# A change to a kernel

A Trainium2 kernel in raw Bass. Each change is traced through the code before it is run; then its result is given, and at the end why.

## The inputs

From the reference program:

~~~python
D_MODEL = 1024
BATCH = 1
SEQ = 1024
DEPTH = 1
MEM_LEN = 256
EPS = 1e-6
SB_HEADS = 16
SB_HEAD_DIM = 64
SB_WIDTH = SB_HEADS * SB_HEAD_DIM
SB_BLOCK = 128
SSD_EXPAND = 2
SSD_INNER = SSD_EXPAND * D_MODEL
SSD_HEAD_DIM = 64
SSD_HEADS = SSD_INNER // SSD_HEAD_DIM
SSD_GROUPS = 4
SSD_HEADS_PER_GROUP = SSD_HEADS // SSD_GROUPS
SSD_STATE = 128
SSD_CONV = 4
SSD_CHUNK = 128
SSD_CONV_DIM = SSD_INNER + 2 * SSD_GROUPS * SSD_STATE
MEM_HEADS = 4
MEM_HEAD_DIM = 256
MEM_WIDTH = MEM_HEADS * MEM_HEAD_DIM
N_BRANCHES = 3
D_FF = 4 * D_MODEL
IN_SIZES = (3 * SB_WIDTH, SSD_INNER, SSD_CONV_DIM, SSD_HEADS, MEM_WIDTH, N_BRANCHES * D_MODEL)
D_IN_PROJ = int(sum(IN_SIZES))
SPLIT_POINTS = tuple(int(v) for v in np.cumsum(IN_SIZES)[:-1])
kernel_name = "hybrid_gated_stickbreak_ssd_memxattn_block"
_drawn_inputs = setup_inputs
def setup_inputs(seed: int = 0) -> dict:
    key = jax.random.key(seed)
    ks = jax.random.split(key, 24)
    nrm = jax.random.normal
    f32 = jnp.float32
    def gain(k, n):
        return 1.0 + 0.05 * nrm(k, (DEPTH, n), f32)
    dt0 = jnp.exp(jax.random.uniform(ks[6], (DEPTH, SSD_HEADS), f32, minval=np.log(1e-3), maxval=np.log(1e-1)))
    dt_bias = dt0 + jnp.log(-jnp.expm1(-dt0))
    return {
        "x": nrm(ks[0], (BATCH, SEQ, D_MODEL), f32),
        "mem": nrm(ks[1], (BATCH, MEM_LEN, D_MODEL), f32),
        "norm_mix_pre": gain(ks[2], D_MODEL),
        "w_in": nrm(ks[3], (DEPTH, D_MODEL, D_IN_PROJ), f32) * D_MODEL ** -0.5,
        "conv_w": nrm(ks[4], (DEPTH, SSD_CONV, SSD_CONV_DIM), f32) * SSD_CONV ** -0.5,
        "conv_b": 0.02 * nrm(ks[5], (DEPTH, SSD_CONV_DIM), f32),
        "dt_bias": dt_bias,
        "a_log": jnp.log(jax.random.uniform(ks[7], (DEPTH, SSD_HEADS), f32, minval=1.0, maxval=16.0)),
        "d_skip": 1.0 + 0.1 * nrm(ks[8], (DEPTH, SSD_HEADS), f32),
        "ssd_norm": gain(ks[9], SSD_INNER),
        "norm_mem": gain(ks[10], D_MODEL),
        "w_mem_kv": nrm(ks[11], (DEPTH, D_MODEL, 2 * MEM_WIDTH), f32) * D_MODEL ** -0.5,
        "w_sb_out": nrm(ks[12], (DEPTH, SB_WIDTH, D_MODEL), f32) * SB_WIDTH ** -0.5,
        "w_ssd_out": nrm(ks[13], (DEPTH, SSD_INNER, D_MODEL), f32) * SSD_INNER ** -0.5,
        "w_mem_out": nrm(ks[14], (DEPTH, MEM_WIDTH, D_MODEL), f32) * MEM_WIDTH ** -0.5,
        "w_o": nrm(ks[15], (DEPTH, D_MODEL, D_MODEL), f32) * D_MODEL ** -0.5,
        "norm_mix_post": gain(ks[16], D_MODEL),
        "norm_mlp_pre": gain(ks[17], D_MODEL),
        "w_up": nrm(ks[18], (DEPTH, D_MODEL, D_FF), f32) * D_MODEL ** -0.5,
        "w_down": nrm(ks[19], (DEPTH, D_FF, D_MODEL), f32) * D_FF ** -0.5,
        "norm_mlp_post": gain(ks[20], D_MODEL),
    }
def setup_inputs(seed=0):
    import zlib
    import numpy as np
    out = dict(_drawn_inputs(seed))
    spreads = {}
    factors = {'conv_b': 16.615, 'norm_mem': 8.0, 'd_skip': 7.632, 'ssd_norm': 8.0}
    for name, (base, spread) in spreads.items():
        noise = np.random.default_rng([zlib.crc32(name.encode()), seed]).standard_normal(out[name].shape)
        drawn = base * np.exp(spread * noise) if base else spread * noise
        out[name] = __import__('jax').numpy.asarray(drawn.astype(out[name].dtype))
    for name, factor in factors.items():
        out[name] = (out[name] * factor).astype(out[name].dtype)
    return out
~~~

## The kernel

This version passes the check below. Parts that the changes do not touch are left out, as marked.

~~~python
from contextlib import ExitStack, contextmanager
from dataclasses import dataclass
from typing import Any
import concourse.bass as bass
from concourse import mybir
F32 = mybir.dt.float32
F32R = mybir.dt.float32r
ALU = mybir.AluOpType
ACT = mybir.ActivationFunctionType
AX_X = mybir.AxisListType.X
P = 128
D = 1024
KB = D // P
S = 1024
TB = S // P
HALF = 512
M = 256
MB = M // P
EPS = 1e-6
SB_PAIRS = 8
SSD_HEADS, GROUPS, HPG = 32, 4, 8
GB = 4
MEM_HEADS = 4
MEM_SCALE = 256.0 ** -0.5
CONV = 4
# ... lines 26 to 31 stand in the diff
    with nc.cleanup_on_exit(), ExitStack() as ctx:
        yield ctx
# ... lines 34 to 59 left out
def split3(hi, lo):
    (ah, bh), (al, bl) = hi, lo
    return ((ah, bh), (ah, bl), (al, bh))
# ... lines 63 to 65 left out
        def sb(n, shape, dt=F32):
            return ctx.enter_context(nc.sbuf_tensor(f"{name}_{n}", shape, dt))
        def sem(n):
            return nc.alloc_semaphore(f"{name}_{n}")
        x_tile, u, square = sb("x", [P, 2, D]), sb("u", [P, 2, D]), sb("sq", [P, D])
        scaled = sb("scaled", [P, 2, D])
        sums, root, rstd = sb("sums", [P, 2]), sb("root", [P, 2]), sb("rstd", [P, 2])
# ... lines 73 to 75 left out
        loaded = [sem(f"loaded{s}") for s in range(2)]
# ... lines 77 to 82 left out
        block = ctx.enter_context(nc.Block())
# ... lines 84 to 145 left out
        self.raw = ctx.enter_context(nc.sbuf_tensor(f"{name}_w", [P, 2, D], F32))
        self.hi = ctx.enter_context(nc.sbuf_tensor(f"{name}_wh", [P, 2, KB, P], F32R))
        self.lo = ctx.enter_context(nc.sbuf_tensor(f"{name}_wl", [P, 2, KB, P], F32R))
        s = [nc.alloc_semaphore(f"{name}_{n}{i}") for n in ("loaded", "hi", "split", "used")
             for i in range(2)]
        self.loaded, self.hi_done, self.split, self.used = s[0:2], s[2:4], s[4:6], s[6:8]
# ... lines 152 to 175 left out
def front(nc, ctx, a, proj, qk, kv, decay, table, dt_out, xh, xl, consts):
    def sb(n, shape, dt=F32):
        return ctx.enter_context(nc.sbuf_tensor(f"fr_{n}", shape, dt))
    def sem(n):
        return nc.alloc_semaphore(f"fr_{n}")
    N_BLOCKS, N_QK, N_KV = Z0, V0, 2 * KB
    FIRST_KV = 5
    SLOTS = 3
# ... lines 184 to 189 left out
    w_hi, w_lo = sb("wh", [P, SLOTS, KB, P], F32R), sb("wl", [P, SLOTS, KB, P], F32R)
# ... lines 191 to 195 left out
    hi_tile, lo_tile = sb("hi", [P, 2, S], F32R), sb("lo", [P, 2, S], F32R)
    wd, wdh, wdl = sb("wd", [P, KB, 32]), sb("wdh", [P, KB, 32], F32R), sb("wdl", [P, KB, 32], F32R)
    bias_row, a_row = sb("bias", [P, 32]), sb("a", [P, 32])
    raw, capped, soft = (sb(n, [P, TB, 32]) for n in ("dtraw", "dtcap", "dtsoft"))
    ps = ctx.enter_context(nc.psum_tensor("fr_ps", [P, 2, S], F32))
# ... lines 201 to 208 left out
    da_out, sums = sb("da", [P, TB, SSD_HEADS]), sb("cs", [P, TB * SSD_HEADS])
# ... lines 210 to 216 left out
    w_loaded, w_rounded, w_split, w_used = (
        [sem(f"{n}{s}") for s in range(SLOTS)] for n in ("wld", "whi", "wsplit", "wused"))
# ... lines 219 to 228 left out
    def columns(t):
        return slice(t * P, (t + 1) * P)
    def by_block(flat):
        return flat.rearrange("p (k t) -> p k t", k=KB)
# ... lines 233 to 528 left out
def stick_breaking(nc, ctx, before, w_in, conv_w, conv_b, proj, qk, y, uh, ul, consts):
    def sb(n, shape, dt=F32):
        return ctx.enter_context(nc.sbuf_tensor(f"sb_{n}", shape, dt))
    def sem(n):
        return nc.alloc_semaphore(f"sb_{n}")
    TILES, V_BLOCKS, KV_BLOCKS = TB + MB, Z0 - V0, 2 * KB
    wth, wtl = sb("wth", [P, TB, HALF], F32R), sb("wtl", [P, TB, HALF], F32R)
    y_tile, out_tile, sigm = sb("y", [P, S]), sb("out", [P, 2, S]), sb("sigm", [P, S])
    beta = sb("beta", [P, 3, S])
    ring = Ring(nc, ctx, "sb", consts)
# ... lines 539 to 544 left out
    rest, padded = sb("rest", [P, 3, S + 1]), sb("padded", [P, CONV - 1 + S])
    ps_z = ctx.enter_context(nc.psum_tensor("sb_psz", [P, S], F32))
    ps_t = ctx.enter_context(nc.psum_tensor("sb_pst", [P, 2, HALF], F32))
# ... lines 548 to 551 left out
        sem(n) for n in ("scores", "beta", "keep", "scanned", "weighted"))
# ... lines 553 to 556 left out
    ps_g = ctx.enter_context(nc.psum_tensor("sb_psg", [P, 2, HALF], F32))
# ... lines 558 to 561 left out
    multiplied = [sem(f"multiplied{h}") for h in range(2)]
    conv_step, sigm_done, silu_done = sem("convstep"), sem("sigm"), sem("silu")
    g_stored = [sem(f"gstored{s}") for s in range(2)]
    STEPS = 2 * TB
    N = SB_PAIRS * STEPS
# ... lines 567 to 592 left out
    def ends(m, h):
        return event_of[m * 2 * PASSES + h * PASSES + PASSES - 1]
# ... lines 595 to 604 left out
        for half in range(2):
# ... lines 606 to 751 left out
        ps = ps_t[:, u % 2, 0:cnt * P].rearrange("p (j t) -> p j t", j=cnt)
# ... lines 753 to 847 left out
    def vector(dve):
# ... lines 849 to 894 left out
        for i in range(EVENTS):
# ... lines 896 to 902 left out
            for m in range(FILL):
# ... lines 904 to 910 left out
                for h in range(2):
                    if kind_of(m) == "z" and i == ends(m, h):
                        silu_of_gate(m, h)
# ... lines 914 to 920 stand in the diff
        def ps(n, shape):
            return ctx.enter_context(nc.psum_tensor(f"ssd_{n}", shape, F32))
        def sem(n):
            return nc.alloc_semaphore(f"ssd_{n}")
        R = HPG
        N = GROUPS * TB
        ring = Ring(nc, ctx, "sg", consts)
        out_tile = sb("out", [P, 2, S])
        w = sb("w", [P, 2, R, P])
        wh, wl = (sb(n, [P, 2, R, P], F32R) for n in ("wh", "wl"))
        a_row, e_pair = sb("arow", [P, 2, R, P]), sb("epair", [P, 4, GB, P])
# ... lines 932 to 934 left out
        off, sq = sb("off", [P, GB, P]), sb("sq", [P, GB, P])
        state, aged = sb("state", [P, R, 64]), sb("aged", [P, R, 64])
        sth, stl = sb("sth", [P, R * 64], F32R), sb("stl", [P, R * 64], F32R)
        bcT = sb("bcT", [P, 2, 2, P])
        bch, bcl = sb("bch", [P, 3, 2, P], F32R), sb("bcl", [P, 3, 2, P], F32R)
# ... lines 940 to 948 stand in the diff
        stored = [sem(f"stored{s}") for s in range(2)]
        bc_hi, bc_split, bc_turned, x_turned = (sem(n) for n in ("bchi", "bcsplit", "bcturned", "xturned"))
        shifted, decayed, cb_done = (sem(n) for n in ("shifted", "decayed", "cb"))
        w_done, w_hi, w_split = (sem(n) for n in ("wdone", "whi", "wsplit"))
        xd_done, xd_hi, xd_split = (sem(n) for n in ("xd", "xdhi", "xdsplit"))
        xe_done, xe_hi, xe_split = (sem(n) for n in ("xe", "xehi", "xesplit"))
        bt_hi, bt_split, skip_done = sem("bthi"), sem("btsplit"), sem("skip")
# ... lines 956 to 958 left out
# ... lines 959 to 964 stand in the diff
        def begins(m):
# ... lines 966 to 973 stand in the diff
# ... lines 974 to 976 left out
        def states(n):
            return sum(has_state(i) for i in range(n))
        block = ctx.enter_context(nc.Block())
        @block.sync
        def _(sp):
# ... lines 982 to 998 left out
            def load_e(n):
                for half in range(2):
                    src = decay[1, n:n + 1].rearrange("a (q h) l -> a q h l", h=2)[:, :, half]
                    sp.dma_start(e_pair[64 * half:64 * half + 64, n % 4],
                                 src.broadcast_to([64, GB, P])).then_inc(e_loaded[n % 4], 16)
            def load_gate(m):
# ... lines 1005 to 1015 stand in the diff
                dst = y[Y_SSD + g * GB:Y_SSD + (g + 1) * GB].rearrange("k p n -> p k n")[:, :, c * P:(c + 1) * P]
                sp.dma_start(dst, yT[:, n % 2]).then_inc(stored[n % 2], 16)
            def store_squares(n):
# ... lines 1019 to 1024 stand in the diff
            sp.dma_start(tables[:], table).then_inc(small_loaded, 16)
            sp.dma_start(drow[:], d_rows).then_inc(small_loaded, 16)
# ... lines 1027 to 1034 left out
            for n in range(N + 1):
                if n + 2 < N:
# ... lines 1037 to 1040 left out
                    sp.wait_ge(skip_done, n + 1)
# ... lines 1042 to 1054 stand in the diff
                    if n == ends(m, 1) // 2 + 1:
# ... lines 1056 to 1059 left out
                    load_e(n + 2)
# ... lines 1061 to 1066 stand in the diff
                sp.wait_ge(stored[s], 16 * N // 2)
                sp.wait_ge(g_stored[s], 16 * GATES // 2)
        @block.tensor
        def _(pe):
# ... lines 1071 to 1119 left out
            def project(slot):
                for x in range(slot * SLOT, (slot + 1) * SLOT):
                    m, h, k, j = x // (2 * PASSES), x // PASSES % 2, x % PASSES // 3, x % 3
                    s = m % 2
                    if k == 0 and j == 0:
                        if h == 0:
                            pe.wait_ge(ring.split[s], m // 2 + 1)
                        if m:
                            pe.wait_ge(half_out[h], m)
                    l, r = split3((ring.hi, uh), (ring.lo, ul))[j]
                    last = nc.tensor.matmul(ps_g[:, h], l[:, s, k], r[:, k, h * HALF:(h + 1) * HALF],
# ... lines 1131 to 1136 stand in the diff
                if n:
# ... lines 1138 to 1143 stand in the diff
                act.wait_ge(bc_loaded[n % 2], 32 * (n // 2 + 1))
# ... lines 1145 to 1148 left out
                nc.scalar.activation(bch[:, n % 3], bcT[:, n % 2], ACT.Copy).then_inc(bc_hi, 1)
            def round_gate(m):
                s = m % 2
                act.wait_ge(ring.loaded[s], 16 * (m // 2 + 1))
                if m >= 2:
                    act.wait_ge(ring.used[s], m // 2)
# ... lines 1155 to 1163 stand in the diff
                                act.wait_ge(half_done, m + 1)
                                if m >= 2:
                                    act.wait_ge(g_stored[m % 2], 16 * (m // 2))
                            nc.scalar.activation(out_tile[:, m % 2, h * HALF:(h + 1) * HALF], ps_g[:, h],
                                                 ACT.Copy).then_inc(half_out[h], 1)
                    if m >= 2 and ends(m - 2, 1) == slot:
                        round_gate(m)
            def decay_of(n):
# ... lines 1172 to 1178 left out
                last.then_inc(shifted, 1)
                act.wait_ge(shifted, n + 1)
                nc.scalar.activation(w[:, b], w[:, b], ACT.Exp, scale=-1.0).then_inc(decayed, 1)
            def square_of(n):
                act.wait_ge(y_done, n + 1)
# ... lines 1184 to 1189 stand in the diff
            round_gate(0)
            decay_of(0)
            round_gate(1)
            for n in range(N + 1):
                b = n % 2
                if n < N:
# ... lines 1196 to 1209 left out
                    if has_state(n):
                        act.wait_ge(xe_done, states(n + 1))
                        nc.scalar.activation(xeh[:, b], xe[:, b].rearrange(flat), ACT.Copy).then_inc(xe_hi, 1)
# ... lines 1213 to 1215 left out
                if n and has_state(n - 1):
                    act.wait_ge(state_done, states(n))
# ... lines 1218 to 1228 stand in the diff
                s, flat = m % 2, "p k n -> p (k n)"
                pool.wait_ge(ring.hi_done[s], m // 2 + 1)
# ... lines 1231 to 1237 stand in the diff
                pool.wait_ge(squared, n + 1)
                if n:
                    pool.wait_ge(sq_done, n)
                nc.gpsimd.tensor_tensor(part_sq[:], sq[:, 0:2], sq[:, 2:4], ALU.add).then_inc(folded, 1)
                pool.wait_ge(folded, n + 1)
                if n >= 2:
                    pool.wait_ge(sq_stored[n % 2], 16 * (n // 2))
                nc.gpsimd.tensor_tensor(sum_sq[:, n % 2], part_sq[:, 0], part_sq[:, 1], ALU.add).then_inc(sq_done, 1)
            rest_of_gate(0)
            pool.wait_ge(small_loaded, 32)
            for n in range(N + 1):
# ... lines 1249 to 1269 left out
                if n and has_state(n - 1) and has_off(n - 1):
                    go, co = (n - 1) // TB, (n - 1) % TB
                    pool.wait_ge(state_done, states(n - 1))
# ... lines 1273 to 1286 stand in the diff
            def rest_of_bc(n):
# ... lines 1288 to 1293 stand in the diff
                b, g, c = n % 2, n // TB, n % TB
                if n < N:
                    heads = slice(g * R, (g + 1) * R)
# ... lines 1297 to 1318 left out
                    dve.wait_ge(w_hi, n + 1)
                    nc.vector.tensor_tensor(wl[:, b], w[:, b], wh[:, b].bitcast(F32), ALU.subtract).then_inc(w_split, 1)
                    if n + 1 < N:
                        rest_of_bc(n + 1)
                    if has_state(n):
# ... lines 1324 to 1329 stand in the diff
                        dve.wait_ge(off_mm, offs(n))
# ... lines 1331 to 1345 left out
                    if has_state(m):
# ... lines 1347 to 1349 left out
                        if has_off(m):
                            dve.wait_ge(aged_done, sum(has_off(i) and has_state(i) for i in range(n)))
                            nc.vector.tensor_tensor(state[:], ps_s[:], aged[:], ALU.add).then_inc(state_done, 1)
                        else:
                            nc.vector.tensor_copy(state[:], ps_s[:]).then_inc(state_done, 1)
# ... lines 1355 to 1361 stand in the diff
    RAW, W_RAW, W_KEPT = 5, 2, 3
# ... lines 1363 to 1365 left out
    def sb(n, shape, dt=F32):
        return ctx.enter_context(nc.sbuf_tensor(f"mg_{n}", shape, dt))
    def sem(n):
        return nc.alloc_semaphore(f"mg_{n}")
    def ps_(n, shape):
        return ctx.enter_context(nc.psum_tensor(f"mg_{n}", shape, F32))
    raw = sb("raw", [P, RAW, S])
# ... lines 1373 to 1376 left out
    vh, vl = sb("vh", [P, MB, M], F32R), sb("vl", [P, MB, M], F32R)
    e, prob = sb("e", [P, M]), sb("prob", [P, M])
    pth, ptl = sb("pth", [P, MB, HALF], F32R), sb("ptl", [P, MB, HALF], F32R)
# ... lines 1380 to 1390 stand in the diff
    y_normed, y_hi, y_split, block_used = (sem(n) for n in ("ynormed", "yhi", "ysplit", "bused"))
    gate_loaded, gate_done = [sem(f"gld{s}") for s in range(2)], sem("gdone")
    multiplied, summed = sem("mult"), sem("summed")
    gain_loaded, ssq_loaded, g_summed, g_rooted, g_inverted = (
        sem(n) for n in ("gain", "ssqld", "gsum", "groot", "ginv"))
    q_loaded, q_hi, q_split, k_loaded, k_hi, k_split = (
        sem(n) for n in ("qld", "qhi", "qsplit", "kld", "khi", "ksplit"))
    v_loaded, v_turned, v_hi, v_split = (sem(n) for n in ("vld", "vturned", "vhi", "vsplit"))
    scores, topped, lessened, e_done, inverted, prob_done = (
# ... lines 1400 to 1405 stand in the diff
        return n // KB * PART + 3 if n % KB < 2 else 2 * n + 1
# ... lines 1407 to 1418 left out
    def y_slot(kk):
        k, begin = kk % KB, kk // KB * PART
# ... lines 1421 to 1432 stand in the diff
            sp.dma_start(raw[:, kk % RAW], y[kk]).then_inc(y_loaded[kk % RAW], 16)
        def load_gate(n):
            if n >= 2:
                if n - 2 < KB:
                    sp.wait_ge(multiplied, n - 1)
# ... lines 1438 to 1454 left out
        def load_v(h):
            if h:
                sp.wait_ge(v_turned, h)
            sp.dma_start(vT[:], kv[KB + h * DB:KB + (h + 1) * DB].rearrange("k p n -> p k n")).then_inc(v_loaded, 16)
        def store_memory(u, d):
# ... lines 1460 to 1481 stand in the diff
                    if slot == MA0 + PERIOD * (u + 1) + d + 1:
# ... lines 1483 to 1504 left out
    def gpsimd(pool):
# ... lines 1506 to 1550 stand in the diff
                    begin(m)
                last = passes(m, (2 * pair, 2 * pair + 1), range(2))
                if pair == KB // 2 - 1:
# ... lines 1554 to 1598 left out
        for slot in range(SLOTS):
# ... lines 1600 to 1610 left out
            for g in range(GROUPS):
# ... lines 1612 to 1617 stand in the diff
                n, h = slot // 2, slot % 2
# ... lines 1619 to 1623 left out
    def scalar(act, early):
# ... lines 1625 to 1639 stand in the diff
        def round_q(u):
# ... lines 1641 to 1643 left out
            nc.scalar.activation(qh[:], qT[:], ACT.Copy).then_inc(q_hi, 1)
# ... lines 1645 to 1668 left out
        def evacuate(u, d):
# ... lines 1670 to 1672 left out
            nc.scalar.activation(y_tile[:], ps_y[:], ACT.Copy).then_inc(y_out, 1)
        def take_root(g, half):
            act.wait_ge(g_summed, 2 * g + half + 1)
            if g >= 2:
# ... lines 1677 to 1683 stand in the diff
            for n in range(N):
# ... lines 1685 to 1712 left out
            early.rounds(act, slot)
# ... lines 1714 to 1726 stand in the diff
            dve.wait_ge(gate_done, n + 1)
            out = merged[:, n % KB] if n < KB else gate[:, n % 2]
            nc.vector.tensor_tensor(out, ps[:, n % 2], gate[:, n % 2], ALU.mult).then_inc(multiplied, 1)
        def invert_root(g, half):
            cols = slice(half * HALF, (half + 1) * HALF)
# ... lines 1732 to 1761 left out
        def rest_of_turned(u, j):
            c = u * STEPS + j
            dve.wait_ge(pt_hi, c + 1)
# ... lines 1765 to 1771 stand in the diff
# ... lines 1772 to 1808 left out
def mix_and_mlp(nc, ctx, merge, merged, w_o, x, mix_gain, mlp_gain, w_up, w_down, closing_gain, h, f_kept, dst, consts):
    def sem(n):
        return nc.alloc_semaphore(f"ff_{n}")
    T_SLOTS, RAW = 3, 3
    N_UP, PAIRS, Q = FF_CHUNKS * KB, FF_CHUNKS * KB // 2, KB // 2
    N_DOWN = 2 * N_UP
    N_ITEMS = N_UP + N_DOWN
    BACK, SUMS = 5, 4
    S1, S2, S3, A22, S4 = range(BACK)
    FIRST_COLS, LAST_COLS = slice(0, HALF), slice(HALF, S)
# ... lines 1819 to 1821 left out
    M_PIECES = [(t, ks) for ks in (FIRST, SECOND, THIRD) for t in range(2)] + [(t, slice(0, KB)) for t in range(2, TB)]
    M_AT = {(t, k): n for n, (t, ks) in enumerate(M_PIECES) for k in range(ks.start, ks.stop)}
# ... lines 1824 to 1833 stand in the diff
        return by_name
    with ExitStack() as plain_view:
        plain = layout(plain_view, "f_", F32)
    with ExitStack() as weights_view:
        weights = layout(weights_view, "o_", F32R)
# ... lines 1839 to 1845 stand in the diff
    wl = [row(weights["near"], Q + k) for k in range(Q)] + [row(weights["far"], Q + k) for k in range(Q)]
    near, far = kept["near"], kept["far"]
# ... lines 1848 to 1851 left out
    p1_kept = [plain["far"][:, 8], plain["far"][:, 9]]
    u2, u3 = plain["far"][:, 10], plain["far"][:, 11]
# ... lines 1854 to 1860 stand in the diff
    scaled, m_square = square[:, 0], square[:, 1]
    acc = ctx.enter_context(nc.psum_tensor("ff_ps", [P, 4, D], F32))
# ... lines 1863 to 1873 left out
    w_loaded, tile_loaded = [sem(f"wld{s}") for s in range(RAW)], [sem(f"tld{s}") for s in range(T_SLOTS)]
    o_hi, o_split, m_hi, m_split = (sem(n) for n in ("ohi", "osplit", "mhi", "msplit"))
    mixed, m_summed, m_rooted, m_inverted, m_scaled, h_added, h_stored = (
        sem(n) for n in ("mixed", "msummed", "mrooted", "minverted", "mscaled", "hadded", "hst"))
# ... lines 1878 to 1881 left out
        sem(n) for n in ("t1made", "t1hi", "t1split", "t2made", "t2hi", "t2split"))
# ... lines 1883 to 1888 left out
        sem(n) for n in ("p1copied", "u2", "u3", "u4", "c22", "c21", "c12"))
# ... lines 1890 to 1893 left out
        sem(n) for n in ("dnhi", "dnsplit", "fhi", "fsplit", "blockused", "partdone"))
    emptied, h_back = [sem(f"emptied{x}") for x in range(2)], sem("hback")
    summed, rooted, inverted, scaled_done, finished, last_added, stored = (
        sem(n) for n in ("summed", "rooted", "inverted", "scaled", "finished", "lastadded", "stored"))
    def columns(t):
        return slice(t * P, (t + 1) * P)
    def by_block(flat):
        return flat.rearrange("p (k t) -> p k t", k=KB)
# ... lines 1902 to 1909 left out
    def by_token(flat):
        return flat.rearrange("p (k t) -> p k t", k=Q)
# ... lines 1912 to 1929 stand in the diff
            for k in range(3, 6):
                load_w(sp, k)
# ... lines 1932 to 2742 left out
        block = ctx.enter_context(nc.Block())
# ... lines 2744 to 2755 left out
def layer(nc, a, out, scratch):
    proj, qk, y, kv, h = (scratch[n] for n in ("proj", "qk", "y", "kv", "h"))
    decay, table, squares = scratch["decay"], scratch["table"], scratch["squares"]
    with ExitStack() as ctx:
        def sb(c, n, shape, dt=F32):
            return c.enter_context(nc.sbuf_tensor(n, shape, dt))
        consts = {n: sb(ctx, n, [P, P]) for n in ("ident", "tri", "hidden", "ones")}
        small = sb(ctx, "small", [P, 32])
# ... lines 2764 to 2769 stand in the diff
                with ExitStack() as f:
                    first, signals = front(nc, f, a, proj, qk, kv, decay, table, dt, xh, xl, consts)
                stick, early_loads = stick_breaking(nc, begin, signals, a["w_in"], a["conv_w"], a["conv_b"], proj, qk, y,
                                                    xh, xl, consts)
                block = begin.enter_context(nc.Block())
# ... lines 2775 to 2790 left out
                @block.vector
# ... lines 2792 to 2802 stand in the diff
            @block.sync
# ... lines 2804 to 2826 left out
    w_in = x["w_in"][0]
# ... lines 2828 to 2830 left out
    def columns(v):
        return np.ascontiguousarray(v.reshape(-1, P).T)
    return {
        "x": x["x"][0], "mem": x["mem"][0],
        "w_in": tiles(np.concatenate([w_in[:, :n_qkv_z_xbc], w_in[:, n_qkv_z_xbc + n_dt:]], axis=1)),
# ... lines 2836 to 2845 left out
        "w_branch": tiles(np.concatenate([x["w_sb_out"][0], x["w_ssd_out"][0], x["w_mem_out"][0]], axis=0)),
        "w_o": np.ascontiguousarray(x["w_o"][0].reshape(KB, P, D)), "w_up": tiles(x["w_up"][0]), "w_down": np.ascontiguousarray(x["w_down"][0].reshape(FF_CHUNKS * KB, P, D)),
    }
def kernel(**inputs):
# ... lines 2850 to 2857 left out
    scratch = {n: nc.dram_tensor(f"scratch_{n}", shape, F32, kind=KIND).ap()
# ... lines 2859 to 2864 left out
~~~

## The check

Each version is built for the chip and then run in the instruction-level simulator with its race detector on. The run must end, and the outputs must be finite and agree with the reference within bounds. A version can fail by a data race, a semaphore race, a deadlock, NaN or inf, wrong values, a read of memory that it has not written, or a refusal by the build. The simulator fills memory that was never written with NaN and refuses most reads of bytes that still belong to an earlier tile.

## Change 1, to the kernel above

~~~diff
--- before.py
+++ after.py
@@ -26,6 +26,7 @@
 HIDDEN = -2.0 ** 100
 Q0, K0, V0, Z0, X0, B0, C0, MQ0, G0, N_IN = 0, 8, 16, 24, 40, 56, 60, 64, 72, 96
 Y_SB, Y_SSD, Y_MEM, N_Y = 0, 8, 24, 32
+FIRST_PAIRS, FIRST_SPLIT = 2, 6
 FF_CHUNKS = 4
 @contextmanager
 def stage(nc):
@@ -914,7 +915,7 @@
             if i >= Y_LAG and (i - Y_LAG) % 4 == 3:
                 add_halves((i - Y_LAG) // 4)
     return Programs(sync, gpsimd, tensor, scalar, vector), early_loads
-def ssd(nc, w_in, proj, y, squares, decay, table, dt, d_rows, uh, ul, consts):
+def ssd(nc, w_in, w_out, proj, y, squares, decay, table, dt, d_rows, uh, ul, plain_ul, ps_first, consts):
     with stage(nc) as ctx:
         def sb(n, shape, dt_=F32):
             return ctx.enter_context(nc.sbuf_tensor(f"ssd_{n}", shape, dt_))
@@ -940,9 +941,10 @@
         bth, btl = sb("bth", [P, 2, P], F32R), sb("btl", [P, 2, P], F32R)
         part_sq, sum_sq, cb = sb("psq", [P, 2, P]), sb("ssq", [P, 2, P]), sb("cb", [P, P])
         tables, drow = sb("tables", [P, 3, TB, SSD_HEADS]), sb("drow", [P, GROUPS * GB])
-        ps_bc, ps_x = ps("psbc", [P, 2, P]), ps("psx", [P, R, 64])
+        ps_g = ps_first[:, 0].rearrange("p (h n) -> p h n", h=2)
+        ps_x = ps_first[:, 1, 0:HALF].rearrange("p (r d) -> p r d", r=R)
+        ps_bc = ps_first[:, 1, HALF:HALF + 2 * P].rearrange("p (a n) -> p a n", a=2)
         ps_y, ps_off, ps_s = ps("psy", [P, GB, 2, P]), ps("psoff", [P, GB, P]), ps("pss", [P, R, 64])
-        ps_g = ps("psg", [P, 2, HALF])
         small_loaded = sem("small")
         bc_loaded, x_loaded, a_loaded, e_loaded = (
             [sem(f"{n}{s}") for s in range(k)] for n, k in (("bcld", 2), ("xld", 2), ("ald", 2), ("eld", 4)))
@@ -959,6 +961,8 @@
         s_mm, aged_done, state_done, st_hi, st_split = (sem(n) for n in ("smm", "aged", "state", "sthi", "stsplit"))
         half_done, half_out = sem("halfdone"), [sem(f"halfout{h}") for h in range(2)]
         g_stored = [sem(f"gstored{s}") for s in range(2)]
+        u_free, first_hi, first_split = sem("ufree"), sem("firsthi"), sem("firstsplit")
+        first_loaded = [sem(f"firstld{k}") for k in range(KB)]
         GATES = 3 * KB
         PASSES = KB * 3
         SLOT = GATES * 2 * PASSES // (2 * N)
@@ -966,8 +970,10 @@
             return m * 2 * PASSES // SLOT
         def ends(m, h):
             return (m * 2 * PASSES + h * PASSES + PASSES - 1) // SLOT
-        def gate_row(m):
-            return G0 + m
+        def weights_of(m):
+            return w_in[G0 + m] if m < GATES else w_out[m - GATES]
+        def first_raw(k):
+            return a_row[:, k].rearrange("p r l -> p (r l)") if k < 2 else plain_ul[:, k]
         def has_off(n):
             return n % TB > 0
         def has_state(n):
@@ -1005,11 +1011,11 @@
                 s = m % 2
                 if m >= 2:
                     sp.wait_ge(ring.split[s], m // 2)
-                sp.dma_start(ring.raw[:, s], w_in[gate_row(m)]).then_inc(ring.loaded[s], 16)
+                sp.dma_start(ring.raw[:, s], weights_of(m)).then_inc(ring.loaded[s], 16)
             def store_gate(m):
                 for h in range(2):
                     sp.wait_ge(half_out[h], m + 1)
-                sp.dma_start(proj[gate_row(m)], out_tile[:, m % 2]).then_inc(g_stored[m % 2], 16)
+                sp.dma_start(proj[G0 + m], out_tile[:, m % 2]).then_inc(g_stored[m % 2], 16)
             def store_y(n):
                 g, c = n // TB, n % TB
                 sp.wait_ge(y_done, n + 1)
@@ -1019,6 +1025,14 @@
                 g, c = n // TB, n % TB
                 sp.wait_ge(sq_done, n + 1)
                 sp.dma_start(squares[g][:, c * P:(c + 1) * P], sum_sq[:, n % 2]).then_inc(sq_stored[n % 2], 16)
+            def load_first(k):
+                if k < 2:
+                    sp.wait_ge(shifted, N - 1 + k)
+                elif k < KB - 1:
+                    sp.wait_ge(u_free, k + 1)
+                else:
+                    sp.wait_ge(ring.used[(GATES - 1) % 2], GATES // 2)
+                sp.dma_start(first_raw(k), y[Y_SB + k]).then_inc(first_loaded[k], 16)
             load_bc(0)
             load_gate(0)
             load_x(0)
@@ -1042,13 +1056,18 @@
                     load_x(n + 2)
                     sp.wait_ge(shifted, n + 1)
                     load_a(n + 2)
-                for m in range(2, GATES):
+                for m in range(2, GATES + 2):
                     if n == max(1, begins(m) // 2 - 3):
                         load_gate(m)
+                if n == N:
+                    for k in range(1, KB):
+                        load_first(k)
                 if n >= 2:
                     store_y(n - 2)
                 if n < N:
                     load_z(n)
+                if n == N - 1:
+                    load_first(0)
                 if n >= 4:
                     store_squares(n - 4)
                 for m in range(GATES):
@@ -1061,6 +1080,8 @@
             store_y(N - 1)
             for n in range(N - 3, N):
                 store_squares(n)
+            for k in range(FIRST_SPLIT, KB):
+                sp.wait_ge(first_loaded[k], 16)
             for s in range(2):
                 sp.wait_ge(sq_stored[s], 16 * N // 2)
             for s in range(2):
@@ -1131,6 +1152,26 @@
                                             start=(k == 0 and j == 0), stop=(k == KB - 1 and j == 2))
                     if k == KB - 1 and j == 2:
                         last.then_inc(ring.used[s] if h else half_done, 1)
+                    if m == GATES - 1 and h == 1 and k < KB - 1 and j == 2:
+                        last.then_inc(u_free, 1)
+            def begin_merge(block, pair):
+                if pair == 0:
+                    pe.wait_ge(ring.split[block], GATES // 2 + 1)
+                    if block == 0:
+                        for h in range(2):
+                            pe.wait_ge(half_out[h], GATES)
+                    else:
+                        pe.wait_ge(xd_done, N)
+                        pe.wait_ge(cb_done, N)
+                        pe.wait_ge(bt_split, states(N))
+                for h in range(2):
+                    cols = slice(h * HALF, (h + 1) * HALF)
+                    for k in (2 * pair, 2 * pair + 1):
+                        if h == 0:
+                            pe.wait_ge(first_split, k + 1)
+                        for j, (l, r) in enumerate(split3((ring.hi, uh), (ring.lo, ul))):
+                            nc.tensor.matmul(ps_first[:, block, cols], l[:, block, k], r[:, k, cols],
+                                             start=(k == 0 and j == 0), stop=(k == KB - 1 and j == 2))
             for n in range(N):
                 front(n)
                 project(2 * n)
@@ -1138,6 +1179,9 @@
                     back(n - 1)
                 project(2 * n + 1)
             back(N - 1)
+            for pair in range(FIRST_PAIRS):
+                for block in range(2):
+                    begin_merge(block, pair)
         @block.scalar
         def _(act):
             def round_bc(n):
@@ -1155,9 +1199,9 @@
                 nc.scalar.activation(ring.hi[:, s].rearrange("p k n -> p (k n)"), ring.raw[:, s],
                                      ACT.Copy).then_inc(ring.hi_done[s], 1)
             def evacuate(slot):
-                for m in range(GATES):
+                for m in range(GATES + 2):
                     for h in range(2):
-                        if ends(m, h) == slot:
+                        if m < GATES and ends(m, h) == slot:
                             if h:
                                 act.wait_ge(ring.used[m % 2], m // 2 + 1)
                             else:
@@ -1184,6 +1228,11 @@
                 if n:
                     act.wait_ge(folded, n)
                 nc.scalar.activation(sq[:], yT[:, n % 2], ACT.Square).then_inc(squared, 1)
+            def round_first(k):
+                act.wait_ge(first_loaded[k], 16)
+                if k < 2:
+                    act.wait_ge(u_free, k + 1)
+                nc.scalar.activation(uh[:, k], first_raw(k), ACT.Copy).then_inc(first_hi, 1)
             flat = "p r d -> p (r d)"
             act.wait_ge(small_loaded, 32)
             round_bc(0)
@@ -1218,11 +1267,17 @@
                     if offs(n):
                         act.wait_ge(off_mm, offs(n))
                     nc.scalar.activation(sth[:], state[:].rearrange(flat), ACT.Copy).then_inc(st_hi, 1)
+                if n == N - 1:
+                    for k in range(2):
+                        round_first(k)
                 if n < N:
                     evacuate(2 * n + 1)
                 if n >= 2:
                     square_of(n - 2)
+            for k in range(2, FIRST_SPLIT - 1):
+                round_first(k)
             square_of(N - 1)
+            round_first(FIRST_SPLIT - 1)
         @block.gpsimd
         def _(pool):
             def rest_of_gate(m):
@@ -1231,7 +1286,7 @@
                 nc.gpsimd.tensor_tensor(ring.lo[:, s].rearrange(flat), ring.raw[:, s],
                                         ring.hi[:, s].rearrange(flat).bitcast(F32), ALU.subtract).then_inc(ring.split[s], 1)
             def rest_of_gates(slot):
-                for m in range(2, GATES):
+                for m in range(2, GATES + 2):
                     if ends(m - 2, 1) == slot:
                         rest_of_gate(m)
             def fold_squares(n):
@@ -1273,14 +1328,17 @@
                     nc.gpsimd.tensor_tensor(
                         aged[:], state[:], tables[:, 2, co, go * R:(go + 1) * R][:, :, None].broadcast_to([P, R, 64]),
                         ALU.mult).then_inc(aged_done, 1)
+                if n == N:
+                    rest_of_gates(2 * N - 1)
+                    for x in range(N - 3, N - 1):
+                        fold_squares(x)
                 if n:
                     pool.wait_ge(summed, 2 * n)
                     nc.gpsimd.tensor_tensor(yT[:, 1 - b], yT[:, 1 - b], skip[:, 1 - b], ALU.add).then_inc(skipped, 1)
                     pool.wait_ge(skipped, n)
                     pool.wait_ge(z_loaded[1 - b], 16 * ((n - 1) // 2 + 1))
                     nc.gpsimd.tensor_tensor(yT[:, 1 - b], yT[:, 1 - b], zT[:, 1 - b], ALU.mult).then_inc(y_done, 1)
-            for n in range(N - 3, N):
-                fold_squares(n)
+            fold_squares(N - 1)
         @block.vector
         def _(dve):
             flat = "p r d -> p (r d)"
@@ -1288,6 +1346,9 @@
                 dve.wait_ge(bc_hi, n + 1)
                 nc.vector.tensor_tensor(bcl[:, n % 3], bcT[:, n % 2], bch[:, n % 3].bitcast(F32),
                                         ALU.subtract).then_inc(bc_split, 1)
+            def rest_of_first(k):
+                dve.wait_ge(first_hi, k + 1)
+                nc.vector.tensor_tensor(ul[:, k], first_raw(k), uh[:, k].bitcast(F32), ALU.subtract).then_inc(first_split, 1)
             rest_of_bc(0)
             dve.wait_ge(small_loaded, 32)
             for n in range(N + 1):
@@ -1324,6 +1385,9 @@
                         dve.wait_ge(xe_hi, states(n + 1))
                         nc.vector.tensor_tensor(xel[:, b], xe[:, b].rearrange(flat), xeh[:, b].bitcast(F32),
                                                 ALU.subtract).then_inc(xe_split, 1)
+                if n == N:
+                    for k in range(2):
+                        rest_of_first(k)
                 if n:
                     m = n - 1
                     if has_off(m):
@@ -1355,7 +1419,10 @@
                         dve.wait_ge(st_hi, states(n))
                         nc.vector.tensor_tensor(stl[:], state[:].rearrange(flat), sth[:].bitcast(F32),
                                                 ALU.subtract).then_inc(st_split, 1)
-def merge_branches(nc, ctx, w_out, proj, kv, y, squares, ssd_gain, merged, consts):
+            for k in range(2, FIRST_SPLIT):
+                rest_of_first(k)
+    return ring.hi, ring.lo
+def merge_branches(nc, ctx, w_out, proj, kv, y, squares, ssd_gain, merged, yh, yl, plain_yl, ps, first_wh, first_wl, consts):
     gates_of = (0, 1, 1, 2)
     PARTS, PART = 4, 2 * KB
     N, SLOTS = PARTS * KB, PARTS * 2 * KB
@@ -1380,11 +1447,10 @@
     y_tile = sb("y", [P, HALF])
     w_raw = sb("w", [P, W_RAW, D])
     w_hi, w_lo = sb("wh", [P, W_KEPT, KB, P], F32R), sb("wl", [P, W_KEPT, KB, P], F32R)
-    yh, yl = sb("yh", [P, KB, S], F32R), sb("yl", [P, KB, S], F32R)
     gate = sb("gate", [P, 2, S])
     gain = sb("gain", [P, GROUPS * GB])
     top, less, total, share = (sb(n, [P, 2]) for n in ("top", "less", "total", "share"))
-    ps, ps_s, ps_t = ps_("ps", [P, 2, S]), ps_("pss", [P, HALF]), ps_("pst", [P, HALF])
+    ps_s, ps_t = ps_("pss", [P, HALF]), ps_("pst", [P, HALF])
     ps_y, ps_n = ps_("psy", [P, HALF]), ps_("psn", [P, HALF])
     w_loaded, w_hi_done, w_split, w_used = [sem(f"wld{s}") for s in range(W_RAW)], sem("whi"), sem("wsplit"), sem("wused")
     y_loaded = [sem(f"yld{s}") for s in range(RAW)]
@@ -1400,6 +1466,10 @@
         sem(n) for n in ("scores", "topped", "less", "e", "inverted", "prob"))
     turned, pt_hi, pt_split, y_mm, y_out = (sem(n) for n in ("turned", "pthi", "ptsplit", "ymm", "yout"))
     stored = sem("stored")
+    def raw_of(kk):
+        return raw[:, kk % RAW] if kk >= KB else plain_yl[:, kk]
+    def weights_of(n):
+        return (w_hi[:, n % W_KEPT], w_lo[:, n % W_KEPT]) if n >= 2 else (first_wh[:, n], first_wl[:, n])
     def memory_step(slot):
         return divmod(slot - MA0, PERIOD) if MA0 <= slot < MA0 + UNITS * PERIOD + 2 else (None, None)
     def last_slot(n):
@@ -1421,12 +1491,12 @@
         return begin - PART + 5 + 2 * k if k < RAW else begin + (0, 0, 1)[k - RAW]
     def sync(sp, early):
         def load_w(n):
-            if n >= W_RAW:
-                sp.wait_ge(w_split, n - W_RAW + 1)
+            if n >= 2 + W_RAW:
+                sp.wait_ge(w_split, n - W_RAW - 1)
             sp.dma_start(w_raw[:, n % W_RAW], w_out[n]).then_inc(w_loaded[n % W_RAW], 16)
         def load_y(kk):
-            if kk >= RAW:
-                sp.wait_ge(y_split, kk - RAW + 1)
+            if kk >= KB + RAW:
+                sp.wait_ge(y_split, kk - RAW + 1 - FIRST_SPLIT)
             if kk >= 3 * KB:
                 h, d = (kk - 3 * KB) // DB, kk % DB
                 sp.wait_ge(stored, 16 * (2 * (2 * h + 1) + d + 1))
@@ -1460,22 +1530,15 @@
             h, half = u // 2, u % 2
             sp.wait_ge(y_out, 2 * u + d + 1)
             sp.dma_start(y[Y_MEM + h * DB + d][:, half * HALF:(half + 1) * HALF], y_tile[:]).then_inc(stored, 16)
-        load_w(0)
-        load_y(0)
-        load_w(1)
-        for kk in range(1, 5):
-            load_y(kk)
+        load_w(2)
+        load_w(3)
         load_gate(0)
-        load_w(2)
-        for kk in range(5, KB):
-            load_y(kk)
         load_gate(1)
         load_k(0)
         load_q(0)
         load_v(0)
         sp.dma_start(gain[:], ssd_gain).then_inc(gain_loaded, 16)
         load_squares(0)
-        load_w(3)
         for slot in range(SLOTS):
             for u in range(UNITS):
                 for d in range(DB):
@@ -1506,45 +1569,45 @@
         flat = "p k n -> p (k n)"
         def split_w(n):
             hi, lo = w_hi[:, n % W_KEPT].rearrange(flat), w_lo[:, n % W_KEPT].rearrange(flat)
-            pool.wait_ge(w_loaded[n % W_RAW], 16 * (n // W_RAW + 1))
-            if n >= W_KEPT:
+            pool.wait_ge(w_loaded[n % W_RAW], 16 * (n // W_RAW))
+            if n >= 2 + W_KEPT:
                 pool.wait_ge(w_used, n - W_KEPT + 1)
             nc.gpsimd.tensor_tensor(hi, w_raw[:, n % W_RAW], consts["one"][:].broadcast_to([P, D]),
                                     ALU.mult).then_inc(w_hi_done, 1)
-            pool.wait_ge(w_hi_done, n + 1)
+            pool.wait_ge(w_hi_done, n - 1)
             nc.gpsimd.tensor_tensor(lo, w_raw[:, n % W_RAW], hi.bitcast(F32), ALU.subtract).then_inc(w_split, 1)
         def add(n):
             pool.wait_ge(multiplied, n + 1)
             if n >= 2 * KB:
                 pool.wait_ge(summed, n - 2 * KB + 1)
             nc.gpsimd.tensor_tensor(merged[:, n % KB], merged[:, n % KB], gate[:, n % 2], ALU.add).then_inc(summed, 1)
-        for n in range(3):
+        for n in range(2, 4):
             split_w(n)
         for slot in range(SLOTS + 1):
             for n in range(KB, N):
                 if slot == multiply_slot(n):
                     add(n)
-            for n in range(3, N):
+            for n in range(4, N):
                 if slot == last_slot(n - 3) + 1:
                     split_w(n)
     def tensor(pe):
         def passes(n, ks, hs):
-            p, s, w = n // KB, n % 2, n % W_KEPT
+            p, s = n // KB, n % 2
+            w_hi_n, w_lo_n = weights_of(n)
             for h in hs:
                 cols = slice(h * HALF, (h + 1) * HALF)
                 for k in ks:
-                    if h == 0:
-                        pe.wait_ge(y_split, p * KB + k + 1)
-                    for j, (l, r) in enumerate(split3((w_hi, yh), (w_lo, yl))):
-                        last = nc.tensor.matmul(ps[:, s, cols], l[:, w, k], r[:, k, cols],
+                    if h == 0 and p * KB + k >= FIRST_SPLIT:
+                        pe.wait_ge(y_split, p * KB + k + 1 - FIRST_SPLIT)
+                    for j, (l, r) in enumerate(split3((w_hi_n, yh), (w_lo_n, yl))):
+                        last = nc.tensor.matmul(ps[:, s, cols], l[:, k], r[:, k, cols],
                                                 start=(k == 0 and j == 0), stop=(k == KB - 1 and j == 2))
                     if n % KB == KB - 1 and h == 1 and k < KB - 1:
                         last.then_inc(block_used, 1)
             return last
         def begin(n):
-            pe.wait_ge(w_split, n + 1)
-            if n >= 2:
-                pe.wait_ge(multiplied, n - 1)
+            pe.wait_ge(w_split, n - 1)
+            pe.wait_ge(multiplied, n - 1)
         def two_blocks(n, pair):
             for m in (n, n + 1):
                 if pair == 0:
@@ -1612,6 +1675,8 @@
                 if slot in (STAT_AT[g], STAT_AT[g] + 1):
                     sum_squares(g, slot - STAT_AT[g])
             p, i = divmod(slot, PART)
+            if slot < FIRST_PAIRS:
+                continue
             if i < 4:
                 two_blocks(p * KB, i)
             else:
@@ -1625,15 +1690,15 @@
         def round_y(kk):
             if is_normed(kk):
                 act.wait_ge(y_normed, kk - KB + 1)
-            else:
-                act.wait_ge(y_loaded[kk % RAW], 16 * (kk // RAW + 1))
+            elif kk >= KB:
+                act.wait_ge(y_loaded[kk % RAW], 16 * ((kk - KB) // RAW + 1))
             if kk >= KB:
                 p, k = kk // KB, kk % KB
                 if k < KB - 1:
                     act.wait_ge(block_used, (p - 1) * (KB - 1) + k + 1)
                 else:
                     act.wait_ge(w_used, p * KB)
-            nc.scalar.activation(yh[:, kk % KB], raw[:, kk % RAW], ACT.Copy).then_inc(y_hi, 1)
+            nc.scalar.activation(yh[:, kk % KB], raw_of(kk), ACT.Copy).then_inc(y_hi, 1)
         def sigmoid(n):
             act.wait_ge(gate_loaded[n % 2], 16 * (n // 2 + 1))
             nc.scalar.activation(gate[:, n % 2], gate[:, n % 2], ACT.Sigmoid).then_inc(gate_done, 1)
@@ -1677,7 +1742,7 @@
                 act.wait_ge(y_normed, GB * (g - 1))
             nc.scalar.activation(rstd[:, g % 2, half * HALF:(half + 1) * HALF], ps_n[:], ACT.Sqrt, scale=1.0 / (GB * P),
                                  bias=consts["eps"][:]).then_inc(g_rooted, 1)
-        for kk in range(KB):
+        for kk in range(FIRST_SPLIT, KB):
             round_y(kk)
         for slot in range(SLOTS):
             u, j = memory_step(slot)
@@ -1714,13 +1779,13 @@
     def vector(dve, early):
         def normalize(kk):
             g = (kk - KB) // GB
-            dve.wait_ge(y_loaded[kk % RAW], 16 * (kk // RAW + 1))
+            dve.wait_ge(y_loaded[kk % RAW], 16 * ((kk - KB) // RAW + 1))
             dve.wait_ge(g_inverted, 2 * g + 2)
             nc.vector.scalar_tensor_tensor(raw[:, kk % RAW], raw[:, kk % RAW], gain[:, kk - KB:kk - KB + 1],
                                            rstd[:, g % 2], ALU.mult, ALU.mult).then_inc(y_normed, 1)
         def rest_of_y(kk):
-            dve.wait_ge(y_hi, kk + 1)
-            nc.vector.tensor_tensor(yl[:, kk % KB], raw[:, kk % RAW], yh[:, kk % KB].bitcast(F32),
+            dve.wait_ge(y_hi, kk + 1 - FIRST_SPLIT)
+            nc.vector.tensor_tensor(yl[:, kk % KB], raw_of(kk), yh[:, kk % KB].bitcast(F32),
                                     ALU.subtract).then_inc(y_split, 1)
         def multiply(n):
             dve.wait_ge(w_used, n + 1)
@@ -1765,7 +1830,7 @@
             cols = slice(j * P, (j + 1) * P)
             nc.vector.tensor_tensor(ptl[:, :, cols], ps_t[:, 0:M].rearrange("p (m t) -> p m t", m=MB),
                                     pth[:, :, cols].bitcast(F32), ALU.subtract).then_inc(pt_split, 1)
-        for kk in range(KB):
+        for kk in range(FIRST_SPLIT, KB):
             rest_of_y(kk)
         dve.wait_ge(gain_loaded, 16)
         for slot in range(SLOTS + 1):
@@ -1824,10 +1889,10 @@
     def layout(stack, view, dt):
         def sb(n, shape, dt):
             return stack.enter_context(nc.sbuf_tensor(f"ff_{view}{n}", shape, dt))
-        by_name = {"vh": sb("vh", [P, KB, S], dt), "w": sb("w", [P, RAW, D], F32),
+        by_name = {"far": sb("far", [P, 16, HALF], dt), "sq": sb("sq", [P, 2, S], F32), "total": sb("total", [P, 6, D], dt),
+                   "vh": sb("vh", [P, KB, S], dt), "w": sb("w", [P, RAW, D], F32),
                    "mh": sb("mh", [P, T_SLOTS, KB, P], F32R), "ml": sb("ml", [P, T_SLOTS, KB, P], F32R),
-                   "near": sb("near", [P, 16, HALF], dt), "vl": sb("vl", [P, KB, S], dt), "far": sb("far", [P, 16, HALF], dt),
-                   "sq": sb("sq", [P, 2, S], F32), "total": sb("total", [P, TB, D], dt)}
+                   "near": sb("near", [P, 16, HALF], dt), "vl": sb("vl", [P, KB, S], dt), "rest": sb("rest", [P, 2, D], dt)}
         sb("end", [P, 48], F32)
         by_name |= {"gains": sb("gains", [P, KB], F32), "mstats": sb("mstats", [P, 6, TB], F32),
                     "stats": sb("stats", [P, 3, TB], F32)}
@@ -1839,7 +1904,7 @@
     kept = layout(ctx, "", F32R)
     vh, vl, mh, ml, raw, square = (kept[n] for n in ("vh", "vl", "mh", "ml", "w", "sq"))
     gains, m_stats, stats = (kept[n] for n in ("gains", "mstats", "stats"))
-    total = plain["total"]
+    total, total_rest = plain["total"], plain["rest"]
     def row(region, n):
         return region[:, 2 * n:2 * n + 2].rearrange("p a n -> p (a n)")
     wh = [row(weights["near"], k) for k in range(Q)] + [row(weights["far"], k) for k in range(Q)]
@@ -1854,7 +1919,7 @@
     f_tiles = [row(plain["far"], 6), row(plain["far"], 7), square[:, 0], square[:, 1]]
     back = [kept["total"][:, n] for n in (2, 0, 1, 4, 5)]
     back_hi, back_lo = [x[:, 0:HALF] for x in back], [x[:, HALF:D] for x in back]
-    sums = [total[:, (3, 6)[n // 2], (n % 2) * HALF:(n % 2 + 1) * HALF] for n in range(SUMS)]
+    sums = [x[:, half * HALF:(half + 1) * HALF] for x in (total[:, 3], total_rest[:, 0]) for half in range(2)]
     out_tiles, h_tiles = plain["vh"], plain["vl"]
     closing, closing_square = row(plain["near"], 0), square[:, 0]
     tile, gain, u = total[:, 0:3], total[:, 3], total[:, 4:6]
@@ -1912,18 +1977,18 @@
     def f_raw(n):
         return sums[n % SUMS]
     def v_of(t):
-        return by_block(total[:, 4 if t == TB - 1 else 6])
+        return by_block(total[:, 4] if t == TB - 1 else total_rest[:, 0])
     def t2_raw(j):
-        return plain["near"][:, 4:8, columns(j)] if j else by_token(total[:, 7, 0:HALF])
+        return plain["near"][:, 4:8, columns(j)] if j else by_token(total_rest[:, 1, 0:HALF])
     def t3_raw(j):
-        return plain["near"][:, 12:16, columns(j)] if j else by_token(total[:, 7, HALF:D])
+        return plain["near"][:, 12:16, columns(j)] if j else by_token(total_rest[:, 1, HALF:D])
     def load_w(sp, k):
         if k >= RAW:
             sp.wait_ge(o_split, k - RAW + 1)
         sp.dma_start(raw[:, k % RAW], w_o[k]).then_inc(w_loaded[k % RAW], 16)
     def early_loads(sp, slot):
         if slot == 52:
-            sp.wait_ge(merge.y_split, N_Y)
+            sp.wait_ge(merge.y_split, N_Y - FIRST_SPLIT)
             for k in range(3):
                 load_w(sp, k)
         if slot == 58:
@@ -2764,6 +2829,9 @@
         consts |= {"one": small[:, 0:1], "eps": small[:, 1:2]}
         set_constants(nc, consts)
         dt = sb(ctx, "dt", [P, TB, SSD_HEADS])
+        with ExitStack() as plain_view:
+            sb(plain_view, "f_uh", [P, KB, S])
+            plain_ul = sb(plain_view, "f_ul", [P, KB, S])
         with ExitStack() as c:
             xh, xl = sb(c, "uh", [P, KB, S], F32R), sb(c, "ul", [P, KB, S], F32R)
             with stage(nc) as begin:
@@ -2792,11 +2860,16 @@
                 def _(dve):
                     first.vector(dve)
                     stick.vector(dve)
-            ssd(nc, a["w_in"], proj, y, squares, decay, table, dt, a["d_skip"], xh, xl, consts)
+            ps_first = c.enter_context(nc.psum_tensor("first_ps", [P, 2, S], F32))
+            first_weights = ssd(nc, a["w_in"], a["w_branch"], proj, y, squares, decay, table, dt, a["d_skip"], xh, xl,
+                                plain_ul, ps_first, consts)
         with stage(nc) as rest:
             with ExitStack() as c:
+                yh, yl = sb(c, "yh", [P, KB, S], F32R), sb(c, "yl", [P, KB, S], F32R)
                 merged = sb(c, "merged", [P, KB, S])
-                merging, signals = merge_branches(nc, c, a["w_branch"], proj, kv, y, squares, a["ssd_norm"], merged, consts)
+                ps = c.enter_context(nc.psum_tensor("merge_ps", [P, 2, S], F32))
+                merging, signals = merge_branches(nc, c, a["w_branch"], proj, kv, y, squares, a["ssd_norm"], merged, yh, yl,
+                                                  plain_ul, ps, *first_weights, consts)
             mixing, early = mix_and_mlp(nc, rest, signals, merged, a["w_o"], a["x"], a["norm_mix_post"].broadcast_to([P, D]), a["norm_mlp_pre"],
                                         a["w_up"], a["w_down"], a["norm_mlp_post"].broadcast_to([P, D]), h, proj, out, consts)
             block = rest.enter_context(nc.Block())
~~~

### Trace

**Step 1. Inventory, hunk by hunk.**
- Constants: `FIRST_PAIRS=2`, `FIRST_SPLIT=6`.
- `ssd` signature: adds `w_out`, `plain_ul`, `ps_first`.
- PSUM: `ps_g`, `ps_x`, `ps_bc` become views of `ps_first`.
- Semaphores: `u_free`, `first_hi`, `first_split`, `first_loaded[8]`.
- `weights_of`, `first_raw`: blocks 24 and 25 are `w_out[0:2]`; raw y sits in `a_row` or `plain_ul`.
- Sync: `load_first`, two more ring loads, final waits for blocks 6 and 7.
- Tensor: `u_free` increments and `begin_merge`.
- Scalar, Pool, Vector: `round_first`, two more ring splits, earlier folds, `rest_of_first`.
- Merge: y blocks 0..5 and weights 0, 1 arrive from `ssd`; the counts of `w_split`, `w_hi_done`, `y_hi`, `y_split` shift; slots 0, 1 are skipped.
- `layout`: `far`, `sq`, `total` move to the front; `total` splits into six rows plus `rest`.
- `layer`: plain view, `first_ps`, `yh`/`yl` before `merged`, `merge_ps`.

**Step 2. PSUM views.** `first_ps` is [P,2,S] F32, 8 KiB, 4 banks. `ps_g` has banks 0 and 1, `ps_x` bank 2 (512 words), `ps_bc` bank 3 (256 words). `psy` takes 4 KiB, `psoff` 2 KiB, `pss` 2 KiB. The sum is 16 KiB, exactly eight banks, and no two views share a bank.

**Step 3. Ring blocks 24 and 25.** N=32, GATES=24, PASSES=24, SLOT=18. `begins(24)`=64, so its load is at n=29, waiting `split[0]>=12`, which is block 22, at slot `ends(20,1)`=1007//18=55. Block 25: `begins`=66, n=30, waiting `split[1]>=12`, block 23, slot 58. Scalar rounds 24 at slot `ends(22,1)`=61 and 25 at slot 63, each after the previous block's `ring.used>=12`. Pool's `rest_of_gates(2*N-1)` covers slot 63 at n==N. The in-loop slot calls are left out. `begin_merge` waits `split>=13`, which is m=24 or 25. The counts agree.

**Step 4. Does round_first in iteration 31 block Scalar in a cycle?** It needs `u_free>=2`. The increments sit at x=1104+24+2=1130 and 1133. Slot 62 spans 1116..1133, so both are in `project(62)`, ahead of `back(30)`. That slot needs `half_out[1]>=23`, evacuated at slot 61, and `half_out[0]>=23`, at slot 59. Neither lies behind `round_first`. The other need is `first_loaded[0:2]`: sync waits `shifted>=31` and `>=32`, and the preceding sync work needs `y_done>=30`, `sq_done>=28` and `half_out>=23`, all from earlier iterations. No cycle from the printed lines. Had block 23's second half begun one slot later, Scalar would have been stuck before `evacuate(63)`.

**Step 5. Overwriting the operands.** Block k of `ul` is reloaded after `u_free>=k+1` for k=2..6. The increment is on j==2 of h==1, after the hi·lo pass at j=1, and matmuls complete in program order. k=7 waits `ring.used[1]>=12`, the very last matmul. `uh[:, k]` for k<2 has its own `u_free` wait; for k>=2 the DMA's wait precedes the loaded wait. `a_row` slot 0 last serves n=30 (`shifted` 31), slot 1 n=31 (`shifted` 32). `rest_of_first` for k>=2 subtracts in place over identical bytes.

**Step 6. End of ssd.** Pool folds 29 and 30 in iteration 32. Fold 30 needs `squared>=31` (`square_of(30)`, Scalar iteration 32, needing `y_done>=31` from Pool iteration 31) and `sq_stored[0]>=240` (square 28, issued in sync iteration 32 after `store_y(30)`). Neither waits on Pool's final `y_done`. Scalar's last `square_of(31)` waits for `y_done` 32; Pool reaches it once `summed` is 64. Vector first does `rest_of_first(0..1)`, needing `first_hi` 2, already given in Scalar iteration 31. Rounding 5 follows, and Vector splits 2..5. This terminates.

**Step 7. begin_merge banks.** Block 0 waits `half_out[h]>=24`, so banks 0 and 1 have been evacuated. Block 1 waits `xd_done`, `cb_done` and `bt_split`. The readers of `ps_x` and `ps_bc` are in left-out lines; `skip` combines with the transposed `yT`, and sync's `skip_done` wait before `load_x` indicates that it reads the SBUF x tile. Each half starts once, at k=0, j=0. The Trainium skill's PSUM page says has_written bits belong to physical PSUM and persist, so the group can continue in the next stage at k=4 with start false. `first_ps` and `merge_ps` are each the first PSUM allocation, the same banks 0..3.

**Step 8. Addresses kept across the stage.** After the constants and `dt`, `uh` is at 0..32 KiB and `ul` at 32..64. `ring.raw` follows at 64..72, hi 72..80, lo 80..88, if nothing precedes the ring. The new `yh`, `yl` land at 0..64 and `merged` at 64..96. Does `merged` destroy the weights still in use? `merged[:,0:2]` is raw, already consumed; `merged[:,2]` begins at hi. `multiply(2)` waits `w_used>=3`, and block 2's matmuls follow blocks 0 and 1 on the same engine. That closes the overlap. Blocks 6 and 7 of raw y are at `plain_ul`, waited for by the sync loop over `first_loaded`.

**Step 9. Merge counts, weights.** n=2: raw slot 0, wait 16, kept slot 2, `w_hi_done>=1`, `begin` waits `w_split>=1`. n=4: load waits `w_split>=1` (n=2 split), loaded wait 32, kept slot 1 is unused before. n=5 waits `w_used>=3`, block 2, same kept slot. n=31: `w_split>=30`, the total.

**Step 10. Merge counts, y.** kk=6 gives `y_hi` 1, `y_split` 1; k=6 matmul waits 1. kk=8 uses raw slot 3, first load, 16. kk=13 waits `y_split>=3`, which is kk=8, then 32 on slot 3. kk=31: the matmul waits 26, and the early loader waits `N_Y - 6`=26. Slots 0 and 1 skip pairs 0 and 1, whose k=0..3 passes were made earlier.

**Step 11. The new layout.** In KiB: far 0..32, sq 32..40, total 40..64, vh 64..96, w 96..108, mh 108..120, ml 120..132, near 132..164, vl 164..196, rest 196..204. `vh` coincides with `merged` again. w, mh, ml and near keep their distance from it, and everything from 204 on is where it was. `far` now lies on `yh`; whether an early rounding writes far before the last merge matmul is in left-out lines. The early raw loads 0..2 overlay merge `raw`, free at `y_split` 26. All printed uses of rows 6 and 7 move to `rest`.

**Step 12. Weighing.** No fault appears on the printed lines. The riskiest access is the cross-stage use of `ring.hi` beneath `merged`, closed by `dve.wait_ge(w_used, n + 1)`. Next is the Scalar block in iteration 31, closed by both increments falling in slot 62. The remaining doubt is with left-out early code around `far` and the slot calls on Pool. The forecast is that it passes.

Verdict before the run: it passes the check (chance of passing: 77 in 100).

### Result

The version read memory that it had not written, or went out of bounds.

~~~text
RuntimeError: Attempt to read data for sbuf tensor yh (id: 100) accessed memory that's potentially conflicting with
  - uh (line 2826, 
~~~

## Trying a fix

The message, cut after "line 2826,", says that a read of `yh` (id 100) touched bytes still belonging to `uh`. Counted through the hunks, line 2826 is the `return c.enter_context(...)` of `sb` in `layer`, which allocated `uh`. `round_first` writes blocks 0 to 5 through `uh`, and `rest_of_first` through `ul`. The change then allocates `yh, yl` over them, and `passes` reads blocks 0 to 5 there with no earlier write by those names: only blocks 6 and 7 are rounded first. Equal addresses do not transfer ownership. A repair has to read through the tensors that were written, as `first_weights` already does, while the space stays reserved beneath `merged`. Passing `xh, xl` does both without copies. `merge_ps` has the same slip: it continues sums begun in `ps_first`, so `ps_first` is passed too.

~~~diff
--- before.py
+++ after.py
@@ -2866,9 +2866,10 @@
         with stage(nc) as rest:
             with ExitStack() as c:
-                yh, yl = sb(c, "yh", [P, KB, S], F32R), sb(c, "yl", [P, KB, S], F32R)
+                for n in ("yh", "yl"):
+                    sb(c, n, [P, KB, S], F32R)
                 merged = sb(c, "merged", [P, KB, S])
-                ps = c.enter_context(nc.psum_tensor("merge_ps", [P, 2, S], F32))
-                merging, signals = merge_branches(nc, c, a["w_branch"], proj, kv, y, squares, a["ssd_norm"], merged, yh, yl,
-                                                  plain_ul, ps, *first_weights, consts)
+                c.enter_context(nc.psum_tensor("merge_ps", [P, 2, S], F32))
+                merging, signals = merge_branches(nc, c, a["w_branch"], proj, kv, y, squares, a["ssd_norm"], merged, xh, xl,
+                                                  plain_ul, ps_first, *first_weights, consts)
             mixing, early = mix_and_mlp(nc, rest, signals, merged, a["w_o"], a["x"], a["norm_mix_post"].broadcast_to([P, D]), a["norm_mlp_pre"],
                                         a["w_up"], a["w_down"], a["norm_mlp_post"].broadcast_to([P, D]), h, proj, out, consts)
~~~

Blocks 0 to 5 and the PSUM sums are now written and read through one tensor each, across both stages. Later merge writes use the same handles, and `plain_ul` still owns raw blocks 6 and 7. The reservations keep every address, the full eight PSUM banks and the SBUF total, and no semaphore count moves. The risk left is a fault hidden behind this one, likely in left-out early code that writes `far` over the y blocks. Passing is the likelier end. Chance of passing: 84 in 100.

The patched version passed the check.

The run confirms that reading through `xh, xl` and `ps_first` passes; the patched version was not run on a chip. Addresses, values and waits stay as they were, so the patch quiets the check over an unchanged program. It gives up nothing of the change. The PSUM line was not tested alone, so whether `merge_ps` would have been refused is not proven. The forecast's risk around `far`, marked there as likely, did not show. Passing `xh, xl` does not by itself keep the space beneath `merged` reserved, as the text before the run has it: the bare allocations of `yh`, `yl` do that.

## Why change 1 failed

The rule comes from the check: written bytes belong to the tensor they were written through, and most reads through a later tensor are refused. Before the change, `for kk in range(KB): round_y(kk)` and the like loop of `rest_of_y` wrote all eight blocks through `yh` and `yl` before their use. A chip has only the bytes, and the Trainium skill's PSUM page says that tensors aliasing a bank share its bits: only the checker objects.

The trace in hindsight. Step 8 reached the place and closed the wrong question: "The new `yh`, `yl` land at 0..64". It compared addresses and asked only whether `merged` destroys the weights. The check's own sentence about bytes of an earlier tile, set beside the new allocation and `range(FIRST_SPLIT, KB)`, raised the question of which tensor had written blocks 0..5.

Step 10 left the same gap with the k=0..3 passes that "were made earlier": blocks 4 and 5 are first used in the merge, and blocks 2 to 7 of the output need k=0..3 again.

Step 7 argued from the chip's persistent bits that the group could go on in the next stage. That leaves the new name `merge_ps` untested. The diff offered a contrast: `ring.hi`, `ring.lo` and `plain_ul` are handed over as existing handles, while `yh`, `yl` and `ps` are allocated anew. The patched version hands these over in the same way.

Step 12 is false where it says that no fault appears on the printed lines: the allocation, `range(FIRST_SPLIT, KB)` and the skipped slots are all printed. The recounted semaphore values in steps 3, 4, 9 and 10 hold. The last sentence of step 4 does not follow: had the second half begun in slot 63, its wait `half_out[1]>=23` would still be met by the evacuation at slot 61, so nothing printed makes `project(63)` wait for `evacuate(63)`, and on the printed lines Scalar would only have waited longer.

To carry over. When a change carries data from one stage to the next by placing a new tensor over the old one's bytes, check for each first read that the bytes were written through that same tensor, since this simulator refuses most reads of inherited bytes even when the addresses match.
